# A change to a kernel

A Trainium2 kernel in raw Bass. Each change is traced through the code before it is run; then its result is given, and at the end why.

## The inputs

From the reference program:

~~~python
D_MODEL = 1024
BATCH = 1
SEQ = 256
DEPTH = 2
N_MIXERS = 2
N_EVEN = (DEPTH + 1) // 2
N_ODD = DEPTH // 2
NORM_EPS = 1e-6
RWKV_HEAD_DIM = 64
RWKV_HEADS = D_MODEL // RWKV_HEAD_DIM
LORA_DECAY = 64
LORA_AAA = 64
LORA_MV = 32
LORA_GATE = 160
LNX_EPS = 64e-5
N_SHIFT_MIX = 6
S5_GROUP = 16
S5_GROUPS = D_MODEL // S5_GROUP
S5_STATE = 64
S5_DT_MIN = 1e-3
S5_DT_MAX = 1e-1
S5_EIG_MAX = -1e-4
D_FF = 2816
N_EXPERTS = 8
TOP_K = 2
D_EXPERT = 3584
MOE_BLOCK = 256
kernel_name = 'rwkv7_s5_moe_hybrid'
~~~

The reference program's inputs, by name, type and shape:

~~~text
x: float32 [1, 256, 1024]
norm_mix: float32 [2, 1024]
norm_ffn: float32 [2, 1024]
final_norm: float32 [1024]
rwkv_mu: float32 [1, 6, 1024]
rwkv_w_rkv: float32 [1, 3, 1024, 1024]
rwkv_w0: float32 [1, 1024]
rwkv_w1: float32 [1, 1024, 64]
rwkv_w2: float32 [1, 64, 1024]
rwkv_a0: float32 [1, 1024]
rwkv_a1: float32 [1, 1024, 64]
rwkv_a2: float32 [1, 64, 1024]
rwkv_g1: float32 [1, 1024, 160]
rwkv_g2: float32 [1, 160, 1024]
rwkv_k_k: float32 [1, 1024]
rwkv_k_a: float32 [1, 1024]
rwkv_r_k: float32 [1, 16, 64]
rwkv_lnx_w: float32 [1, 1024]
rwkv_lnx_b: float32 [1, 1024]
rwkv_w_o: float32 [1, 1024, 1024]
rwkv_v0: float32 [0, 1024]
rwkv_v1: float32 [0, 1024, 32]
rwkv_v2: float32 [0, 32, 1024]
s5_lam_re: float32 [1, 64, 64]
s5_lam_im: float32 [1, 64, 64]
s5_log_step: float32 [1, 64]
s5_b_re: float32 [1, 64, 64, 16]
s5_b_im: float32 [1, 64, 64, 16]
s5_c_re: float32 [1, 64, 16, 64]
s5_c_im: float32 [1, 64, 16, 64]
s5_d: float32 [1, 1024]
s5_w_glu: float32 [1, 1024, 2048]
s5_b_glu: float32 [1, 2048]
ffn_gate: float32 [1, 1024, 2816]
ffn_up: float32 [1, 1024, 2816]
ffn_down: float32 [1, 2816, 1024]
moe_router: float32 [1, 1024, 8]
moe_gate: float32 [1, 8, 1024, 3584]
moe_up: float32 [1, 8, 1024, 3584]
moe_down: float32 [1, 8, 3584, 1024]
~~~

## The kernel

This version passes the check below. Parts that the changes do not touch are left out, as marked.

~~~python
from contextlib import ExitStack
import math
import numpy as np
import concourse.bass as bass
from concourse import mybir
F32 = mybir.dt.float32
I32 = mybir.dt.int32
U32 = mybir.dt.uint32
ALU = mybir.AluOpType
ACT = mybir.ActivationFunctionType
F32R = mybir.dt.float32r
AX_X = mybir.AxisListType.X
# ... lines 13 to 19 left out
CH = 64
# ... lines 21 to 33 left out
CHUNKS = T // STEP
FM = FE // P
NP = FM // 2
SLOTS = 96
STRIPS = SLOTS // 32
GROUPS = FM * STRIPS // 4
RA, RB = 7, 7
# ... lines 41 to 79 left out
def build(nc, xT, prm_d, con_d, wsq, wffn, wglu, wmoe, lora1_d, lora2_d, s5p_d, s5b_d, s5c_d, rout_d, out_d):
    with ExitStack() as ctx:
# ... lines 82 to 89 left out
        def S(name):
            if name not in names:
                names[name] = ctx.enter_context(nc.semaphore(name))
            return names[name]
# ... lines 94 to 140 left out
        WC = at("WC", [P, KC, 4], F32, off=r(116) * 1024)
# ... lines 142 to 198 left out
        SEL = at("SEL", [P, 2, SLOTS], F32, r(70))
        SELT = at("SELT", [SLOTS, T], F32R, r(71))
        MSG = at("MSG", [P, P], F32, r(104))
        MHF = at("MHF", [P, P], F32, off=r(104) * 1024 + 512)
        MHT = at("MHT", [P, RB * SLOTS], F32, r(105))
        XTOK = at("XTOK", [P, 2, D], F32, r(56))
        XGT = at("XGT", [P, KC, SLOTS], F32, r(64))
        OH = at("OH", [SLOTS, D], F32R, r(80))
        OL = at("OL", [SLOTS, D], F32R, r(84))
        OQ = at("OQ", [SLOTS, D // 4], F32, r(88))
# ... lines 209 to 213 left out
        GSL = at("GSL", [SLOTS, 1], F32, off=r(111) * 1024 + 384)
# ... lines 215 to 218 left out
        PS = ctx.enter_context(nc.psum_tensor("PS", [P, 8, 512], F32))
# ... lines 220 to 228 left out
        def flat(ap):
            return ap.rearrange("p a b -> p (a b)")
# ... lines 231 to 244 left out
        def pair_done(b, p):
            return b * GROUPS + 3 * (p // 2) + 2 + p % 2
# ... lines 247 to 254 left out
        SPREAD_BANK = {0: 3, 1: 3, 2: 4, 4: 0}
# ... lines 256 to 259 left out
        def spread_scale(n, chunks):
            first = SPREAD_BANK[n]
            return PS[:, first:first + 4, 0:QT].unsqueeze(1).to_broadcast([P, chunks, 4, QT])
        halves = (slice(0, KC // 2), slice(KC // 2, KC))
# ... lines 264 to 272 left out
        def _(sp):
            for n, h in enumerate(halves):
# ... lines 275 to 308 left out
            def load_block(b, ex, first=False):
                for p in range(NP + LAG):
                    if p < NP:
                        if p >= RA:
                            sp.wait_ge(S("m_gu"), pair_done(b, p - RA))
                        elif not first:
                            sp.wait_ge(S("m_gu"), pair_done(b - 1, p - RA + NP))
# ... lines 316 to 318 left out
                    if p >= LAG:
                        for i in (2 * (p - LAG), 2 * (p - LAG) + 1):
                            if not first or i >= RB:
# ... lines 322 to 339 left out
        def _(act):
# ... lines 341 to 348 left out
            for n, h in enumerate(halves):
# ... lines 350 to 352 left out
            for j in range(KC):
                if j == KC // 2:
                    root(0)
                act.activation(HNP[:, j, 1:T + 1], HT[:, j, :], ACT.Copy, scale=prm("mix0", j)).then_inc(S("x_gain"), 1)
            def project_out(m, part, dest):
                act.wait_ge(S("used"), 4 * m + part + 1)
                act.activation(flat(dest[:, 2 * part:2 * part + 2, :]), PS[:, part % 2, :], ACT.Copy)\
# ... lines 360 to 366 left out
            def weight_high(n):
# ... lines 368 to 372 left out
                for h in range(2):
                    cols = slice(h * D, (h + 1) * D)
                    act.activation(RHI[:, n % 2, cols], w[:, cols], ACT.Copy).then_inc(S("w_hi"), 1)
            def input_high(dest, src, ready):
                act.wait_ge(S("mixed"), ready)
                for h in halves:
                    act.activation(flat(dest[:, h, :]), flat(src[:, h, :]), ACT.Copy).then_inc(S("x_hi"), 1)
# ... lines 380 to 388 left out
            act.activation(TL[64:128, :], PS[64:128, 2, 0:T], ACT.Copy).then_inc(S("lora_act"), 1)
# ... lines 390 to 421 left out
            for g in range(NG):
                pair = slice(2 * g, 2 * g + 2)
                for n, dest in enumerate((VT, KT, BT)):
                    act.wait_ge(S("t_ps"), 4 * g + n + 1)
                    act.activation(dest[:, pair, :, :].rearrange("p a b c -> p (a b c)"), PS[:, 4 + n, :], ACT.Copy)\
                       .then_inc(S("t_sb"), 1)
                act.wait_ge(S("t_ps"), 4 * g + 4)
                act.activation(PA[g // 2][:, g % 2, :, 1, :], PS[:, 7, :].rearrange("p (a b) -> p a b", b=CH), ACT.Copy)\
                   .then_inc(S("t_sb"), 1)
            for g in range(NG):
                act.wait_ge(S("pv_ps"), g + 1)
                act.activation(PA[g // 2][:, g % 2, :, 0, :], PS[:, g % 2, :].rearrange("p (a b) -> p a b", b=CH), ACT.Copy)\
                   .then_inc(S("pv_sb"), 1)
            for m in range(4 * (LEVELS - 1)):
                act.wait_ge(S("y_ps"), m + 1)
                act.activation(flat(YS[:, m % 4]), PS[:, m % 2, :], ACT.Copy).then_inc(S("y_sb"), 1)
            for g in range(NG):
                act.wait_ge(S("ug_ps"), g + 1)
                act.activation(PA[g // 2][:, g % 2, 0:4, :, :].rearrange("p a b c -> p (a b c)"), PS[:, 0, :], ACT.Copy)\
                   .then_inc(S("ug_act"), 1)
            for c in range(3):
                act.wait_ge(S("c_ps"), c + 1)
                act.activation(flat(SS[:, c]), PS[:, 5 + c, :], ACT.Copy).then_inc(S("s_sb"), 1)
            for g in range(2):
                act.wait_ge(S("yt_ps"), g + 1)
                act.activation(flat(YY[:, 2 * g:2 * g + 2, :]), PS[:, Y_BANK[g], :], ACT.Copy).then_inc(S("yt_act"), 1)
# ... lines 448 to 453 left out
            def ffn_hi_a(t, h):
# ... lines 455 to 457 left out
                act.activation(WHI[:, (t + 1) % 2, cols], FRA[:, t % 2, cols], ACT.Copy).then_inc(S("f_ahi"), 1)
            def ffn_hi_b(t):
                act.wait_ge(S(f"fb_in{t % 2}"), 16 * (t // 2 + 1))
                act.activation(WHI[:, (t + 1) % 2, NARROW:WIDE], FRB[:, t % 2, :], ACT.Copy).then_inc(S("f_bhi"), 1)
            def output_high(n):
# ... lines 463 to 466 left out
                for h in range(2):
                    cols = slice(h * D, (h + 1) * D)
                    act.activation(WOH[n % 2][:, cols], w[:, cols], ACT.Copy).then_inc(S("w_hi"), 1)
            output_high(0)
            for g in range(NG):
                pair = slice(2 * g, 2 * g + 2)
                act.wait_ge(S("yg"), g + 1)
                act.activation(flat(T1H[:, pair, :]), flat(T1[:, pair, :]), ACT.Copy).then_inc(S("x_hi"), 1)
            output_high(1)
            for t in range(4):
# ... lines 477 to 480 left out
                for j in (2 * t, 2 * t + 1):
                    act.activation(HNF[:, j, :], HT[:, j, :], ACT.Copy, scale=prm("ffn0", j)).then_inc(S("x_gain"), 1)
# ... lines 483 to 488 left out
            for n in range(4):
                pair = slice(2 * n, 2 * n + 2)
                act.wait_ge(S("n_out"), 8 + 2 * (n + 1))
                act.activation(flat(FH[:, pair, :]), flat(HNF[:, pair, :]), ACT.Copy).then_inc(S("f_hi"), 1)
# ... lines 493 to 502 left out
            def expand(dest, src, m, scale=1.0):
                for h in range(2):
                    own = slice(h * STATES, (h + 1) * STATES)
                    act.activation(dest[own, m, :, 16 * h:16 * h + 16], src[own, m, :, :], ACT.Copy, scale=scale)\
                       .then_inc(S("blk"), 1)
            def turned_back(k, n):
# ... lines 509 to 511 left out
                act.activation(flat(BBT[k][:, n // 2, n % 2 * 4:n % 2 * 4 + 4, :]), PS[:, 3, :], ACT.Copy).then_inc(S("bt_sb"), 1)
            def tap_back(n):
                act.wait_ge(S("bb"), 10)
                act.wait_ge(S("bt_ps"), 4 + n + 1)
                act.activation(TAP[n][:, :, :, :].rearrange("p a b c -> p (a b c)"), PS[:, 3, :], ACT.Copy).then_inc(S("bt_sb"), 1)
# ... lines 517 to 521 left out
                    else:
                        turned_back(k, n + x)
            def between(t):
                if t in (1, 3, 4, 5):
                    n = (1, 3, 4, 5).index(t)
                    if n == 0:
                        act.wait_ge(S("zero"), 2)
                        act.wait_ge(S("c_in"), 32)
                    else:
                        act.wait_ge(S("bb"), 2 + 2 * n)
                    expand(CW[:, n], CD[n], 0)
                    expand(CW[:, n], CD[n], 1, -1.0)
                if t in (2, 7, 8, 10):
                    dest, src, ready = {2: (0, 1, 2), 7: (1, 2, 12), 8: (2, 1, 14), 10: (1, 2, 16)}[t]
                    act.wait_ge(S("bb"), ready)
                    if t in (7, 8):
                        act.wait_ge(S("bt_ps"), 6)
                    elif t == 10:
                        act.wait_ge(S("bt_ps"), TURNED[1] + 4)
                    for m in range(2):
                        expand(BK[dest], BD[src], m)
                if t == 9:
                    act.wait_ge(S("bb"), 10)
                    act.wait_ge(S("bt_ps"), 6)
                    expand(CW[:, STEP], CD[0], 0)
                    expand(CW[:, STEP], CD[0], 1, -1.0)
                if t in (16, 20):
                    n = (16, 20).index(t)
                    part = slice(NQ * n, NQ * n + NQ)
                    act.wait_ge(S("table"), NQ * (n + 1))
                    for x in (SIN, COS):
                        act.activation(flat(x[:, part, :]), flat(x[:, part, :]), ACT.Sin, scale=TWO_PI).then_inc(S("trig"), 1)
            for t in range(NFFN):
                act.wait_ge(S("f_ps"), t + 1)
                act.activation(FSG[:, t % 2, :], half(t % 3, 0), ACT.Silu).then_inc(S("f_silu"), 1)
                round_back(t, 0)
                if t + 2 < NFFN:
                    ffn_hi_a(t + 2, 0)
                act.wait_ge(S("f_mul"), t + 1)
                act.activation(FHH[:, t % 2, :], FHF[:, t % 2, :], ACT.Copy).then_inc(S("f_hh"), 1)
                if t + 2 < NFFN:
                    ffn_hi_a(t + 2, 1)
                if t + 1 < NFFN:
                    if t >= 1:
                        act.wait_ge(S("used"), NSQ + t)
                    ffn_hi_b(t + 1)
                round_back(t, 1)
                between(t)
            for g in range(NG):
                act.wait_ge(S("h_out"), 5 + g)
                square(2, SQ2, slice(2 * g, 2 * g + 2))
            root(2)
            for c in range(0, KC, 2):
                act.wait_ge(S("yq_ps"), c + 2)
                act.activation(flat(HN[:, c:c + 2, :]), PS[:, c // 2, :], ACT.Gelu_apprx_tanh).then_inc(S("s_y"), 1)
            for t in range(NGLU):
                act.wait_ge(S("glu_used"), t + 1)
                act.activation(GSG[:, t % 4, :], half(4 + t % 4, 1), ACT.Sigmoid, bias=prm("glu_b", t)).then_inc(S("g_sig"), 1)
                if t < NGLU - 1:
                    act.wait_ge(S("h_out"), 8 + t + 1)
                    square(3, SQG, slice(t, t + 1))
            act.activation(RT[:, 0, 14, 0:1], ones[:, 0:1], ACT.Sqrt)
            act.wait_ge(S("n_var"), SUMMED[3])
            act.activation(RT[:, :, 12, 0:1], RT[:, :, 12, 0:1], ACT.Sqrt).then_inc(S("n_std"), 1)
            act.wait_ge(S("t_rstd"), 1)
            for b in range(2):
                act.wait_ge(S("xt_ps"), b + 1)
                act.activation(XTOK[:, b, :], flat(PS[:, 1 + 3 * b:3 + 3 * b, :]), ACT.Copy, scale=RT[:, b, 13, 0:1])\
                   .then_inc(S("xt_sb"), 1)
            act.wait_ge(S("mask"), 2)
            act.activation(RT[:, :, 7, 0:1], RT[:, :, 6, 0:1], ACT.Exp).then_inc(S("gate_exp"), 1)
            def gate(b, g):
                act.wait_ge(S("m_gu"), b * GROUPS + g + 1)
                if g > 0 or not isinstance(b, int) or b > 0:
                    act.wait_ge(S("m_mul"), b * GROUPS + g)
# ... lines 597 to 603 stand in the diff
                for n in range(STRIPS):
                    act.activation(OQ[strip(n), :], flat(PS[:, 2:4, :])[96:128, n * 256:(n + 1) * 256], ACT.Copy).then_inc(S("o_q"), 1)
                act.wait_ge(S("o_q"), blocks * STRIPS)
# ... lines 607 to 622 stand in the diff
            act.wait_ge(S("meta"), 1)
            last_block = act.value_load(META[0:1, 0:1], min_val=NEXP - 1, max_val=NEXP - 1 + MORE)
            with act.Fori(NEXP - 2, last_block) as b:
                steps(b, False, False)
            steps(last_block, False, True)
            act.activation(NT[:, 0:1], ones[:, 0:1], ACT.Sqrt)
            for n, cols in enumerate((slice(512, 768), slice(0, 512))):
                act.wait_ge(S("end_ps"), n + 1)
                act.activation(OH[:, cols], flat(PS[:, 2:4, :])[0:SLOTS, cols], ACT.Copy, scale=GSL[:, 0:1]).then_inc(S("o_hi"), 1)
            act.wait_ge(S("o_q"), last_block * STRIPS + STRIPS)
            act.activation(OH[:, 768:D], OQ[:, :], ACT.Copy, scale=GSL[:, 0:1]).then_inc(S("o_hi"), 1)
            for n, h in enumerate(halves):
                act.wait_ge(S("h_moe"), 2 * last_block + n + 3)
                square(4, SQE, h)
            root(4)
        @block.tensor
        def _(pe):
            def norm_part(n, sq, part, start, stop, per=1):
                pe.wait_ge(S("sq"), (0, 2, 6, 10, 17)[n] + part + 1)
                one = ONE0[:, :] if n == 0 else ones
                for k in range(part * per, part * per + per):
                    for q in range(4):
                        mm = pe.matmul(PS[32 * q:32 * q + 32, SUM_BANK[n], 0:QT], one[:, 0:32], sq[:, k, q * QT:(q + 1) * QT],
                                       start=start and k == 0, stop=stop and k == KC - 1, skip_group_check=True)
                if stop:
                    mm.then_inc(S("n_sum"), 1)
            def spread_rows(n):
                pe.wait_ge(S("n_var"), SUMMED[n] + 1)
                for q in range(4):
                    rows = slice(32 * q, 32 * q + 32)
                    row = ROW0[rows, :] if n == 0 else CON[rows, C_SPR:C_SPR + P]
                    mm = pe.matmul(PS[:, SPREAD_BANK[n] + q, 0:QT], row, NT[rows, 0:QT], start=True, stop=True)
                mm.then_inc(S("n_sum"), 1)
            def norm(n, sq):
                norm_part(n, sq, 0, True, False, KC // 2)
                norm_part(n, sq, 1, False, True, KC // 2)
                spread_rows(n)
            pe.sem_inc(S("scat_ps"), 2)
            pe.wait_ge(S("padded"), 1)
            for n in range(10):
                pe.matmul(PS[:, 0, 0:P], ONE0[:, :], ONE0[:, :], start=True, stop=True)
            norm(0, XX)
            def products(outs, w, x):
                for h, out in enumerate(outs):
                    for k in range(KC):
                        mm = pe.matmul(out, w[:, h * D + k * P:h * D + (k + 1) * P], x[:, k, :], start=k == 0, stop=k == KC - 1)
                return mm
            def project(m, part, x):
                t = 4 * m + part
                w, landed, value = item(t)
                pe.wait_ge(landed, value)
                if t >= 2:
                    pe.wait_ge(S("sq_out"), t - 1)
                products((half(part % 2, 0), half(part % 2, 1)), w, x).then_inc(S("used"), 1)
            def project_split(n, xh, xl, input_at=None):
                t = SPLIT[n]
                if t >= 2:
                    pe.wait_ge(S("sq_out"), t - 1)
                for h in range(2):
                    pe.wait_ge(S("w_lo"), 2 * n + h + 1)
                    for k in range(KC):
                        if input_at is not None and h == 0 and k % 4 == 0:
                            pe.wait_ge(S("x_lo"), input_at + k // 4 + 1)
                        cols = slice(h * D + k * P, h * D + (k + 1) * P)
                        hi, lo = RHI[:, n % 2, cols], RLO[:, t % NRING, cols]
                        for m, (w, x) in enumerate(((hi, xh), (lo, xh), (hi, xl))):
                            mm = pe.matmul(half(t % 2, h), w, x[:, k, :], start=k == 0 and m == 0, stop=k == KC - 1 and m == 2)
                mm.then_inc(S("used"), 1)
            def lora_in(x, cols, out):
                for k in range(KC):
                    mm = pe.matmul(out, LORA1[:, k, cols[0]:cols[1]], x[:, k, :], start=k == 0, stop=k == KC - 1)
                return mm
            def lora_out(n):
                for j in range(4 * n, 4 * n + 4):
                    for rows, bank in ((slice(0, 64), 4), (slice(64, 128), 6)):
# ... lines 698 to 1028 left out
            def three(out, w, first, xh, xl, k_count, start, stop):
                mm = None
                for k in range(k_count):
                    cols = slice(first + k * P, first + (k + 1) * P)
# ... lines 1033 to 1061 left out
            def turn_round(k, n):
# ... lines 1063 to 1066 left out
                for c in range(4):
                    first = 4 * (n % 2 * 4 + c)
                    tr = pe.transpose(PS[:, 3, c * P:(c + 1) * P], flat(BK[(0, 1, 2, 1)[k]][:, n // 2, first:first + 4, :]), ident)
# ... lines 1070 to 1098 left out
            def drive(part):
                for cc in range(4):
# ... lines 1101 to 1103 left out
                    for m in range(2):
                        for i in range(STEP):
                            for q in range(NQ):
                                first = m * T + cc * CHUNKS
                                mm = pe.matmul(PS[:, 4 * part + q, first:first + CHUNKS], BBT[STEP - 1 - i][strip(q), m, c, :],
# ... lines 1109 to 1133 left out
            def glu_part(t, chunks, first):
                for h in range(2):
                    for k in chunks:
                        if t == 0 and h == 0:
                            pe.wait_ge(S("s_y"), k // 2 + 1)
                        mm = pe.matmul(half(4 + t % 4, h), GLUW[:, t, h * D + k * P:h * D + (k + 1) * P], HN[:, k, :],
                                       start=first and h == 0 and k == chunks[0], stop=k == KC - 1, skip_group_check=True)
# ... lines 1141 to 1177 left out
                    mm = glu_part(t, range(8), True)
                mm.then_inc(S("glu_used"), 1)
                if t > 0:
                    route_part(t - 1)
                    square_part(t - 1)
            def turn_tokens(b, chunks):
                for k in chunks:
                    tr = pe.transpose(PS[:, 1 + 3 * b + k // 4, k % 4 * P:(k % 4 + 1) * P], HG[:, k, b * P:(b + 1) * P], ident)
                return tr
            pe.wait_ge(S("g_mul"), 6)
            turn_tokens(0, range(KC - 1))
            route_part(NGLU - 1).then_inc(S("logits"), 1)
            square_part(NGLU - 1).then_inc(S("n_sum"), 1)
            turn_tokens(0, (KC - 1,)).then_inc(S("xt_ps"), 1)
            turn_tokens(1, range(KC)).then_inc(S("xt_ps"), 1)
            pe.wait_ge(S("mask"), 1)
            cum, m0, m1 = CON[:, C_CUM:C_CUM + P], RT[:, 0, 5, 0:8], RT[:, 1, 5, 0:8]
            pe.matmul(PS[:, 7, 0:16].rearrange("p (b e) -> p b e", b=2), cum, RT[:, :, 5, 0:8], start=True, stop=True,
                      skip_group_check=True)
            pe.matmul(PS[:, 7, 8:16], ones, m0, start=False, stop=True, skip_group_check=True).then_inc(S("logits"), 1)
            pe.matmul(PS[:, 0, 32:40], ones, m0, start=True, stop=False)
            pe.matmul(PS[:, 0, 32:40], ones, m1, start=False, stop=True).then_inc(S("logits"), 1)
            def gate_up(b, g):
                quad, r = divmod(g, 3)
                if r < 2:
                    pe.wait_ge(*rows_in(b, 2 * quad + r))
                for k in range(KC):
                    for a in range(4):
                        e, s = divmod(4 * r + a, STRIPS)
                        mm = pe.matmul(PS[strip(a), GU_BANK[r], 0:T], XGT[:, k, strip(s)],
                                       EXA[(2 * quad + e // 2) % RA][:, e % 2, k * T:(k + 1) * T], start=k == 0, stop=k == KC - 1,
                                       tile_position=(0, 32 * a), skip_group_check=True)
                mm.then_inc(S("m_gu"), 1)
            def down_region(i, r, start, stop):
                for a in range(4):
                    quarter, s = (r, a) if a < STRIPS else (STRIPS, r)
                    mm = pe.matmul(PS[strip(a), 2 + r // 2, r % 2 * 256:(r % 2 + 1) * 256],
                                   MHT[:, i % RB * SLOTS + 32 * s:i % RB * SLOTS + 32 * s + 32],
                                   EXB[i % RB][:, quarter * 256:(quarter + 1) * 256], start=start and r != 1, stop=stop,
                                   tile_position=(0, 32 * a), skip_group_check=True)
                return mm
            def down(b, i):
                pe.wait_ge(*down_in(b, i))
                for r in range(STRIPS):
                    mm = down_region(i, r, i == 0, i == FM - 1)
                mm.then_inc(S("m_used"), 1)
            def downs_after(b, g):
                pe.wait_ge(S("m_ht"), b * GROUPS + g + 2)
                quad, r = divmod(g, 3)
                for i in ((0,), (1,), (2, 3))[r]:
                    down(b, 4 * quad + i)
            def gather(b):
                pe.wait_ge(S("sel"), 3 * b + 2)
                for k in range(KC):
                    for n in range(2):
                        for a in range(4):
                            first = k * P + 32 * a
                            mm = pe.matmul(PS[strip(a), 5 + k // 4, k % 4 * SLOTS:(k % 4 + 1) * SLOTS], XTOK[:, n, first:first + 32],
                                           SEL[:, n, :], start=n == 0, stop=n == 1, tile_position=(0, 32 * a), skip_group_check=True)
                mm.then_inc(S("xg_ps"), 1)
            def slots_back(b):
                pe.wait_ge(S("sel"), 3 * b + 3)
                for n in range(2):
                    pe.transpose(PS[0:SLOTS, 7, n * P:(n + 1) * P], SEL[:, n, :], ident)
                for n in range(2):
                    mm = pe.matmul(PS[0:SLOTS, 7, T:T + 1], SEL[:, n, :], GCOL[:, n, :], start=n == 0, stop=n == 1,
                                   skip_group_check=True)
                mm.then_inc(S("selt_ps"), 1)
            def scatter(blocks, part):
                if part == 1:
                    pe.wait_ge(S("h_moe"), 2 * blocks + 1)
                for n in range(4 * part, 4 * part + 4):
                    out = half(5 + n // 2 % 2, n % 2)
                    pe.matmul(out, OH[:, n * P:(n + 1) * P], SELT[:, :], start=True, stop=False)
                    mm = pe.matmul(out, OL[:, n * P:(n + 1) * P], SELT[:, :], start=False, stop=True)
# ... lines 1253 to 1259 stand in the diff
                        if g == 2 and not first:
                            pe.wait_ge(S("o_lo"), 2 * b)
                            scatter(b, 0)
                        downs_after(b, g - 2)
                        if g == 3 and not first:
                            scatter(b, 1)
                    elif not first:
                        pe.wait_ge(S("m_ht"), b * GROUPS + g)
                        for i in ((FM - 3,), (FM - 2, FM - 1))[g]:
                            down(b - 1, i)
                    if g == 5:
                        slots_back(b)
                    if g == GROUPS - 4 and not last:
                        if not first:
                            pe.wait_ge(S("h_moe"), 2 * b + 2)
# ... lines 1275 to 1281 stand in the diff
            pe.wait_ge(S("meta"), 1)
            last_block = pe.value_load(META[0:1, 0:1], min_val=NEXP - 1, max_val=NEXP - 1 + MORE)
            with pe.Fori(NEXP - 2, last_block) as b:
                block(b, False, False)
            block(last_block, False, True)
            downs_after(last_block, GROUPS - 2)
            pe.wait_ge(S("m_ht"), last_block * GROUPS + GROUPS + 1)
            for i in (FM - 2, FM - 1):
                pe.wait_ge(*down_in(last_block, i))
            for regions in ((2,), (0, 1)):
                for r in regions:
                    for i in (FM - 2, FM - 1):
                        mm = down_region(i, r, False, i == FM - 1)
                mm.then_inc(S("end_ps"), 1)
            for part in range(2):
                pe.wait_ge(S("o_lo"), 2 * last_block + part + 1)
                for n in range(4 * part, 4 * part + 4):
                    out = half((5, 0)[part] + n // 2 % 2, n % 2)
                    pe.matmul(out, OH[:, n * P:(n + 1) * P], SELT[:, :], start=True, stop=False)
                    mm = pe.matmul(out, OL[:, n * P:(n + 1) * P], SELT[:, :], start=False, stop=True)
                mm.then_inc(S("scat_ps"), 1)
            norm(4, SQE)
        @block.vector
        def _(dve):
            link = chain(dve, "dve_chain")
            tt, ts, stt = dve.tensor_tensor, dve.tensor_scalar, dve.scalar_tensor_tensor
            banks0, banks4 = flat(PS[:, 0:4, :]), flat(PS[:, 4:8, :])
            def scale_of_tokens(n):
                dve.wait_ge(S("n_sum"), SUMMED[n])
                ts(NT[:, 0:QT], PS[:, SUM_BANK[n], 0:QT], 1.0 / D, NORM_EPS, ALU.mult, ALU.add).then_inc(S("n_var"), 1)
                dve.wait_ge(S("n_std"), n + 1)
                dve.reciprocal(NT[:, 0:QT], NT[:, 0:QT]).then_inc(S("n_var"), 1)
                dve.wait_ge(S("n_sum"), SUMMED[n] + 1)
            dve.sem_inc(S("h_moe"), 2)
            dve.sem_inc(S("m_ht"), 1)
            dve.memset(ONE0[:, :], 1.0).then_inc(S("padded"), 1)
            link(dve.memset(HNP[:, :, 0:1], 0.0))
            for n in range(1, 4):
                dve.memset(TG[32 * n:32 * n + 32, 1, :], 0.0).then_inc(S("padded"), 1)
            link(dve.memset(ROW0[:, :], 0.0))
            for q in range(4):
                link(dve.memset(ROW0[32 * q:32 * q + 1, :], 1.0))
            scale_of_tokens(0)
            dve.wait_ge(S("const_in"), 16)
            for g in range(NG):
                pair = slice(2 * g, 2 * g + 2)
                dve.wait_ge(S("x_gain"), 2 * g + 2)
                tt(by_quarter(HNP[:, pair, 1:T + 1]), by_quarter(HNP[:, pair, 1:T + 1]), spread_scale(0, 2), ALU.mult)\
                    .then_inc(S("n_out"), 2)
                dve.wait_ge(S("n_out"), 2 * g + 2)
                tt(XX[:, pair, :], HNP[:, pair, 0:T], HNP[:, pair, 1:T + 1], ALU.subtract).then_inc(S("xx"), 1)
                dve.wait_ge(S("xx"), g + 1)
                for j in range(2 * g, 2 * g + 2):
                    stt(XK[:, j, :], XX[:, j, :], prm("mu1", j), HNP[:, j, 1:T + 1], ALU.mult, ALU.add)\
                        .then_inc(S("mixed"), 1)
            def mix(m, dest):
                for j in range(KC):
                    stt(dest[:, j, :], XX[:, j, :], prm(f"mu{m}", j), HNP[:, j, 1:T + 1], ALU.mult, ALU.add)\
                        .then_inc(S("mixed"), 1)
            def states(g):
                pair = slice(2 * g, 2 * g + 2)
                dve.wait_ge(S("g_ps"), g + 1)
                tt(GB[:, :, pair, :], PS[:, 2:4, 0:P].rearrange("p c (j t) -> p c j t", j=2), DW[:, :, pair, :], ALU.add)                    .then_inc(S("gb_sb"), 1)
                tt(RGS[:, pair, 0:2, :], PS[:, 2, P:3 * P].rearrange("p (j c t) -> p j c t", j=2, c=2), AR[:, pair, :, 1, 0, :],
                   ALU.add).then_inc(S("rg_sb"), 1)
                tt(RGS[:, pair, 2, :], PS[:, 3, P:2 * P].rearrange("p (j t) -> p j t", j=2), AR[:, pair, 1, 1, 1, :],
                   ALU.add).then_inc(S("rg_sb"), 1)
            def gated(g):
                pair = slice(2 * g, 2 * g + 2)
                gate = PS[:, G_BANK[g], :].rearrange("p (u t) -> p u t", u=2)
                dve.wait_ge(S("gate_ps"), (2, 3, 4, 1)[g])
                gain = PRM[:, PARAMS.index("ln_w") * KC + 2 * g:PARAMS.index("ln_w") * KC + 2 * g + 2]
                tt(GG[:, pair, :], gate, gain.unsqueeze(2).to_broadcast([P, 2, T]), ALU.mult).then_inc(S("gated"), 1)
                tt(T3[:, pair, :], T3[:, pair, :], gate, ALU.mult).then_inc(S("gated"), 1)
            mix(3, XW)
# ... lines 1357 to 1367 left out
            def input_low(dest, src, high, first):
                for n, h in enumerate(halves):
                    dve.wait_ge(S("x_hi"), first + n + 1)
# ... lines 1371 to 1412 left out
            for g in range(NG):
# ... lines 1414 to 1416 left out
                last = WC[:, pair, :].rearrange("p u c -> p (u c)").unsqueeze(2).to_broadcast([P, 8, CH])
# ... lines 1418 to 1426 left out
                tt(tokens(SG), tokens(AG), last, ALU.mult)
                tt(tokens(WD), tokens(KQ), last, ALU.mult).then_inc(S("hat"), 1)
# ... lines 1429 to 1704 left out
            tt(SQG[:, NGLU - 1, :], HT[:, NGLU - 1, :], HT[:, NGLU - 1, :], ALU.mult).then_inc(S("hg"), 1)
            both = lambda n, w=8: RT[:, :, n, 0:w]
            wide = lambda n, c=0: RT[:, :, n, c:c + 1].to_broadcast([P, 2, 8])
            iota8 = CON[:, C_E8:C_E8 + 8].unsqueeze(1).to_broadcast([P, 2, 8])
            iota1 = CON[:, C_TOK:C_TOK + SLOTS]
            dve.wait_ge(S("logits"), 1)
            link(dve.tensor_copy(both(0), PS[:, 0, 0:16].rearrange("p (b e) -> p b e", b=2)))
            for b in range(2):
                link(dve.max(RT[:, b, 1, 0:8], RT[:, b, 0, 0:8]))
            dve.wait_ge(S("n_sum"), SUMMED[3])
            ts(both(12, 1), PS[:, 3, 0:2].rearrange("p (b e) -> p b e", b=2), 1.0 / D, NORM_EPS, ALU.mult, ALU.add)\
                .then_inc(S("n_var"), 1)
            for b in range(2):
                link(dve.max_index(IDX[:, b, :], RT[:, b, 1, 0:8], RT[:, b, 0, 0:8]))
            link(dve.tensor_copy(both(2), IDX[:, :, :]))
            dve.wait_ge(S("n_std"), 4)
            dve.reciprocal(both(13, 1), both(12, 1)).then_inc(S("t_rstd"), 1)
            link(tt(both(3), iota8, wide(2, 0), ALU.is_equal))
            link(tt(both(4), iota8, wide(2, 1), ALU.is_equal))
            tt(both(5), both(3), both(4), ALU.add).then_inc(S("mask"), 1)
            link(tt(both(6, 1), RT[:, :, 1, 1:2], both(1, 1), ALU.subtract))
            dve.wait_ge(S("t_rstd"), 1)
            tt(both(6, 1), both(6, 1), both(13, 1), ALU.mult).then_inc(S("mask"), 1)
            dve.wait_ge(S("mask"), 1)
            dve.wait_ge(S("logits"), 2)
            link(stt(POS[:, :, 0:8], PS[:, 7, 0:16].rearrange("p (b e) -> p b e", b=2), 1.0, both(5), ALU.add, ALU.mult))
            def slots(col):
                for n in range(2):
                    ts(SEL[:, n, :], iota1, POS[:, n, bass.ds(col, 1)], None, ALU.is_equal).then_inc(S("sel"), 1)
            def slot_gates(col):
                dve.tensor_copy(GCOL[:, :, :], GAT[:, :, bass.ds(col, 1)]).then_inc(S("sel"), 1)
            slots(0)
            over, rank, pick = OV[0:1, 0:2, :], OV[0:1, 2:4, :], OV[0:1, 4:6, :]
            dve.wait_ge(S("logits"), 3)
            ts(OV[0:1, 0, :], PS[0:1, 0, 32:40], float(SLOTS), None, ALU.is_gt).then_inc(S("pos"), 1)
            ts(OV[0:1, 1, :], PS[0:1, 0, 32:40], float(2 * SLOTS), None, ALU.is_gt).then_inc(S("pos"), 1)
            for n in (1, 2):
                link(ts(POS[:, :, 8 * n:8 * n + 8], POS[:, :, 0:8], -float(n * SLOTS), None, ALU.add))
            dve.wait_ge(S("gate_exp"), 1)
            link(ts(both(8, 1), both(7, 1), 1.0, None, ALU.add))
            link(dve.reciprocal(both(8, 1), both(8, 1)))
            link(tt(both(9, 1), both(8, 1), both(7, 1), ALU.mult))
            link(tt(both(10), both(3), wide(8), ALU.mult))
            link(tt(both(11), both(4), wide(9), ALU.mult))
            link(tt(GAT[:, :, 0:8], both(10), both(11), ALU.add))
            for n in (1, 2):
                link(dve.tensor_copy(GAT[:, :, 8 * n:8 * n + 8], GAT[:, :, 0:8]))
            slot_gates(0)
            def blocks_in_order():
                wide_row = lambda x: x.rearrange("p a b -> p (a b)")
                experts = CON[0:1, C_E8:C_E8 + 8].unsqueeze(1).to_broadcast([1, 2, 8])
                link(dve.tensor_tensor_scan(wide_row(rank), CON[0:1, C_ONE:C_ONE + 16], wide_row(over), 0.0, ALU.mult, ALU.add))
                link(tt(rank, rank, over, ALU.mult))
                link(dve.tensor_reduce(OV[0:1, 8, 0:1], wide_row(over), AX_X, ALU.add))
                link(ts(OV[0:1, 8, 0:1], OV[0:1, 8, 0:1], float(NEXP - 1), None, ALU.add))
                for k in range(MORE):
                    link(ts(wide_row(pick), wide_row(rank), float(k + 1), None, ALU.is_equal))
                    link(tt(OV[0:1, 6:8, :], pick, experts, ALU.mult))
                    link(dve.tensor_reduce(OV[0:1, 9, k:k + 1], wide_row(OV[0:1, 6:8, :]), AX_X, ALU.add))
                    link(tt(wide_row(pick), wide_row(pick), CON[0:1, C_TOK + 7:C_TOK + 23], ALU.mult))
                    link(dve.tensor_reduce(OV[0:1, 10, k:k + 1], wide_row(pick), AX_X, ALU.add))
                link(dve.tensor_copy(META[0:1, 0:1], OV[0:1, 8, 0:1]))
                link(dve.tensor_copy(META[0:1, 1:9], CON[0:1, C_E8:C_E8 + 8]))
                link(dve.tensor_copy(META[0:1, 9:9 + MORE], OV[0:1, 9, 0:MORE]))
                link(dve.tensor_copy(META[0:1, 14:22], CON[0:1, C_E8:C_E8 + 8]))
                dve.tensor_copy(META[0:1, 22:22 + MORE], OV[0:1, 10, 0:MORE]).then_inc(S("meta"), 1)
            def product(b, g):
                dve.wait_ge(S("m_silu"), b * GROUPS + g + 1)
                if g > 0 or not isinstance(b, int) or b > 0:
                    dve.wait_ge(S("m_ht"), b * GROUPS + g + 1)
                tt(MHF[:, :], MSG[:, :], PS[:, GU_BANK[g % 3], P:2 * P], ALU.mult).then_inc(S("m_mul"), 1)
                dve.wait_ge(S("m_mul"), b * GROUPS + g + 1)
                for a in range(4):
                    first = (4 * g + a) % (RB * STRIPS) * 32
# ... lines 1779 to 1787 stand in the diff
                dve.wait_ge(S("o_hi"), 2 * blocks)
                stt(OL[:, 0:768], flat(PS[:, 2:4, :])[0:SLOTS, 0:768], GSL[:, 0:1], OH[:, 0:768].bitcast(F32), ALU.mult, ALU.subtract)\
                    .then_inc(S("o_lo"), 1)
                dve.wait_ge(S("o_hi"), 2 * blocks + 1)
                stt(OL[:, 768:D], OQ[:, :], GSL[:, 0:1], OH[:, 768:D].bitcast(F32), ALU.mult, ALU.subtract).then_inc(S("o_lo"), 1)
            def add(blocks, part):
                h = halves[part]
                dve.wait_ge(S("scat_ps"), 2 * blocks + 1 + part)
                tt(flat(HT[:, h, :]), flat(HT[:, h, :]), flat(PS[:, 5:7, :]), ALU.add).then_inc(S("h_moe"), 1)
            def steps(b, first, last):
                for g in range(GROUPS):
                    product(b, g)
                    if g == 1 and not first:
                        out_low(b)
                    if g in (2, 3) and not first:
                        add(b, g - 2)
                    if g == 5:
                        dve.wait_ge(S("selt"), b + 1)
                        dve.tensor_copy(GSL[:, :], PS[0:SLOTS, 7, T:T + 1]).then_inc(S("gsl"), 1)
                    if g == 8 and not last:
                        dve.wait_ge(S("gsl"), b + 1)
                        col = b + 1 if isinstance(b, int) else \
                            dve.value_load(META[0:1, bass.ds(b + 15, 1)], min_val=0, max_val=3 * NEXP - 1)
                        slots(col)
                        slot_gates(col)
# ... lines 1813 to 1822 stand in the diff
            dve.wait_ge(S("meta"), 1)
            last_block = dve.value_load(META[0:1, 0:1], min_val=NEXP - 1, max_val=NEXP - 1 + MORE)
            with dve.Fori(NEXP - 2, last_block) as b:
                steps(b, False, False)
            steps(last_block, False, True)
            def low_of(cols):
                return stt(OL[:, cols], flat(PS[:, 2:4, :])[0:SLOTS, cols], GSL[:, 0:1], OH[:, cols].bitcast(F32), ALU.mult, ALU.subtract)
            dve.wait_ge(S("end_ps"), 1)
            last_quarter(2)
            dve.wait_ge(S("o_hi"), 2 * last_block + 2)
            low_of(slice(512, 768))
            dve.wait_ge(S("end_ps"), 2)
            last_quarter(0)
            last_quarter(1)
            dve.wait_ge(S("o_hi"), 2 * last_block + 3)
            low_of(slice(0, 512)).then_inc(S("o_lo"), 1)
            dve.wait_ge(S("o_hi"), 2 * last_block + 4)
            stt(OL[:, 768:D], OQ[:, :], GSL[:, 0:1], OH[:, 768:D].bitcast(F32), ALU.mult, ALU.subtract).then_inc(S("o_lo"), 1)
            for n, h in enumerate(halves):
                dve.wait_ge(S("scat_ps"), 2 * last_block + 3 + n)
                bank = (5, 0)[n]
                tt(flat(HT[:, h, :]), flat(HT[:, h, :]), flat(PS[:, bank:bank + 2, :]), ALU.add).then_inc(S("h_moe"), 1)
            scale_of_tokens(4)
            for g in range(NG):
                pair = slice(2 * g, 2 * g + 2)
                dve.wait_ge(S("end_g"), g // 2 + 1)
                tt(by_quarter(HN[:, pair, :]), by_quarter(HN[:, pair, :]), spread_scale(4, 2), ALU.mult).then_inc(S("n_out"), 2)
        @block.gpsimd
        def _(pool):
            tt = pool.tensor_tensor
            pool.wait_ge(S("tables_in"), 16)
            eye = CON[:, C_EYE:C_EYE + CH].unsqueeze(1).to_broadcast([P, KC, CH])
            pool.wait_ge(S("hat"), NG)
            pool.wait_ge(S("used"), 12)
            for c in range(2):
                tt(DW[:, c], eye, WC[:, :, c + 1].unsqueeze(2).to_broadcast([P, KC, CH]), ALU.mult).then_inc(S("dw"), 1)
            for l in range(LEVELS):
                mask = CON[:, C_LVL + l * CH:C_LVL + (l + 1) * CH].unsqueeze(1).to_broadcast([P, 8, CH])
                for g in range(NG):
                    if l == 0:
                        pool.wait_ge(S("m_sb"), 4 * g + 2)
                        pool.wait_ge(S("t_ps"), 4 * g + 4)
                    elif l == 2:
                        pool.wait_ge(S("z_ps"), g + 1)
                    elif l > 2:
                        pool.wait_ge(S("y_ps"), 4 * (l - 3) + g + 1)
                    tt(LT[l % 2][:, g], MB[:, 0, g], mask, ALU.mult).then_inc(S("lt"), 1)
            pool.wait_ge(S("yg"), 4)
            pool.dma_start(S5P[:, :, :], s5p_d).then_inc(S("s5_in"), 16)
            for m in range(2):
                pool.dma_start(BD[0][:, m].rearrange("p a b -> p (a b)"), s5b_d[m]).then_inc(S("b_in"), 16)
            for m in range(2):
                pool.dma_start(CD[0][:, m].rearrange("p a b -> p (a b)"), s5c_d[m]).then_inc(S("c_in"), 16)
            pool.wait_ge(S("used"), NSQ)
            pool.memset(CW[:, :, :, :, :].rearrange("p a b c d -> p (a b c d)"), 0.0).then_inc(S("zero"), 1)
            pool.memset(BK2[:, :, :, :].rearrange("p a b c -> p (a b c)"), 0.0).then_inc(S("zero"), 1)
            pool.wait_ge(S("trig"), 4)
            pool.wait_ge(S("used"), NSQ + NFFN)
            for n in range(2 * NQ):
                v, q = n % 2, n % NQ
                pool.wait_ge(S("s_g"), 2 * n + 2)
                if n > 0:
                    pool.wait_ge(S("s_prod"), 4 * n)
                for x, trig in ((SPC, COS), (SPS, SIN)):
                    tt(x[:, :, :], SGS[:, v, :, :], trig[:, n:n + 1, :].to_broadcast([P, 2, T]), ALU.mult).then_inc(S("s_prod"), 1)
                if n >= NQ:
                    pool.wait_ge(S("yq_ps"), 4)
                pool.wait_ge(S("s_prod"), 4 * n + 2)
                tt(PQ[:, q, 0, :], SPC[:, 0, :], SPS[:, 1, :], ALU.subtract).then_inc(S("s_prod"), 1)
                tt(PQ[:, q, 1, :], SPS[:, 0, :], SPC[:, 1, :], ALU.add).then_inc(S("s_prod"), 1)
            gain = PARAMS.index("final") * KC
            pool.wait_ge(S("meta"), 1)
            last_block = pool.value_load(META[0:1, 0:1], min_val=NEXP - 1, max_val=NEXP - 1 + MORE)
            for n, h in enumerate(halves):
                pool.wait_ge(S("h_moe"), 2 * last_block + n + 3)
# ... lines 1898 to 1949 left out
~~~

## The check

Each version is built for the chip and then run in the instruction-level simulator with its race detector on. The run must end, and the outputs must be finite and agree with the reference within bounds. A version can fail by a data race, a semaphore race, a deadlock, NaN or inf, wrong values, a read of memory that it has not written, or a refusal by the build. The simulator fills memory that was never written with NaN and refuses most reads of bytes that still belong to an earlier tile.

## Change 1, to the kernel above

~~~diff
--- before.py
+++ after.py
@@ -597,7 +597,7 @@
                 act.activation(MSG[:, :], PS[:, GU_BANK[g % 3], 0:P], ACT.Silu).then_inc(S("m_silu"), 1)
             def gathered(b):
                 act.wait_ge(S("xg_ps"), b + 1)
-                act.activation(flat(XGT[:, halves[1], :]), PS[:, 6, 0:4 * SLOTS], ACT.Copy).then_inc(S("xg_act"), 1)
+                act.activation(XGT[:, :, :].rearrange("p (a k) s -> p a (k s)", a=2), PS[:, 5:7, 0:4 * SLOTS], ACT.Copy).then_inc(S("xg_act"), 1)
             def out_high(blocks):
                 act.wait_ge(S("m_used"), blocks * FM)
                 act.activation(OH[:, 0:768], flat(PS[:, 2:4, :])[0:SLOTS, 0:768], ACT.Copy, scale=GSL[:, 0:1]).then_inc(S("o_hi"), 1)
@@ -607,16 +607,16 @@
                 act.activation(OH[:, 768:D], OQ[:, :], ACT.Copy, scale=GSL[:, 0:1]).then_inc(S("o_hi"), 1)
             def steps(b, first, last):
                 for g in range(GROUPS):
+                    if g == GROUPS - 1 and not last:
+                        act.wait_ge(S("m_gu"), b * GROUPS + GROUPS)
+                        gathered(b + 1)
                     gate(b, g)
                     if g == 1 and not first:
                         out_high(b)
-                    if g == GROUPS - 1 and not last:
-                        gathered(b + 1)
                     if g == 5:
                         act.wait_ge(S("selt_ps"), b + 1)
                         act.activation(SELT[:, :], PS[0:SLOTS, 7, 0:T], ACT.Copy).then_inc(S("selt"), 1)
-            act.wait_ge(S("xg_ps"), 1)
-            act.activation(flat(XGT[:, halves[1], :]), PS[:, 6, 0:4 * SLOTS], ACT.Copy).then_inc(S("xg_act"), 1)
+            gathered(0)
             steps(0, True, False)
             for b in range(1, NEXP - 2):
                 steps(b, False, False)
@@ -1253,7 +1253,6 @@
                 mm.then_inc(S("scat_ps"), 1)
             def block(b, first, last):
                 pe.wait_ge(S("xg_act"), 1 if first else b + 1)
-                pe.wait_ge(S("xg_dve"), 1 if first else b + 1)
                 for g in range(GROUPS):
                     gate_up(b, g)
                     if g >= 2:
@@ -1275,7 +1274,7 @@
                         gather(b + 1)
             pe.wait_ge(S("xt_sb"), 2)
             gather(0)
-            pe.wait_ge(S("pos"), 1)
+            pe.wait_ge(S("pos"), 2)
             block(0, True, False)
             for b in range(1, NEXP - 2):
                 block(b, False, False)
@@ -1779,9 +1778,6 @@
                     for q in range(4):
                         tr = dve.transpose(MHT[strip(q), first:first + 32], MHF[strip(a), strip(q)])
                 tr.then_inc(S("m_ht"), 1)
-            def gathered(b):
-                dve.wait_ge(S("xg_ps"), b + 1)
-                dve.tensor_copy(flat(XGT[:, halves[0], :]), PS[:, 5, 0:4 * SLOTS]).then_inc(S("xg_dve"), 1)
             def last_quarter(n):
                 dve.tensor_copy(OQ[strip(n), :], flat(PS[:, 2:4, :])[96:128, n * 256:(n + 1) * 256]).then_inc(S("o_q"), 1)
             def out_low(blocks):
@@ -1813,10 +1809,6 @@
                     if g == 9 and first:
                         dve.wait_ge(S("pos"), 2)
                         blocks_in_order()
-                    if g == GROUPS - 1 and not last:
-                        gathered(b + 1)
-            dve.wait_ge(S("xg_ps"), 1)
-            dve.tensor_copy(flat(XGT[:, halves[0], :]), PS[:, 5, 0:4 * SLOTS]).then_inc(S("xg_dve"), 1)
             steps(0, True, False)
             for b in range(1, NEXP - 2):
                 steps(b, False, False)
~~~

### Trace

1. The diff in order.
 - ACT `gathered`: one activation replaces the half-width one. It reads `PS[:, 5:7, 0:4 * SLOTS]` and writes all of `XGT`, with one `xg_act` increment.
 - ACT `steps`: `gathered(b + 1)` moves ahead of `gate(b, GROUPS - 1)`, behind a new wait on `m_gu`.
 - ACT prologue: two inline lines become `gathered(0)`.
 - PE `block`: the `xg_dve` wait goes.
 - PE before block 0: the `pos` wait goes from 1 to 2.
 - DVE: `gathered`, its call in `steps` and the two prologue lines go, and with them the DVE waits on `xg_ps`.

2. Constants. D_EXPERT = 3584 gives FM = 28, taking FE as D_EXPERT; NP = 14, STRIPS = 3, GROUPS = 28*3/4 = 21, T = 256, KC = 8.

3. Operand shapes. `XGT` is [128, 8, 96]; `"p (a k) s -> p a (k s)"` with a=2 gives [128, 2, 384], and k and s merge because they are contiguous. The source is [128, 2, 384] from banks 5 and 6. `gather` writes chunk k to bank `5 + k // 4` at column `k % 4 * 96`, so a = k//4 and the column match element by element. ACT may read PSUM, the Trainium skill (Advanced Engine Details) says one instruction may read several banks, and the output is fp32 in SBUF. Legal and equal in value.

4. Does the new ACT wait close the overwrite of `XGT` while `gate_up(b, ...)` still reads it? `m_gu` rises by one per `gate_up`, so b*21+21 means group 20 of block b has finished; matmuls complete in program order by the Trainium skill's TensorE page. b=0: 21; b=3: 84; symbolic b: the expression `gate(b, 20)` already uses. All reads of the old `XGT` have then ended, both halves included.

5. Can that wait deadlock? `gate_up(b, 20)` needs PE to pass g=19, whose `downs_after(b, 17)` waits `m_ht` at b*21+19. The initial increment supplies 1, so 18 products (0 to 17) suffice, and ACT has run gates up to 19 by then. `xg_ps` b+2 comes from `gather(b + 1)` at g=17, which needs `sel` 3b+5, given by DVE at g=8, and `h_moe` 2b+2, given at g=3. PE at g=20 waits `m_ht` b*21+20, products 0 to 18, which do not need gate 20. No cycle.

6. Counts of `xg_act`: `gathered(0)` gives 1; `block(0)` waits 1. Steps b gives b+2; `block(b + 1)` waits b+2. The last block runs no `gathered`, and its predecessor gave last_block+1, the value waited for. Correct through the Fori.

7. What did the `xg_dve` wait also order? Block b+1 used to begin only after DVE had passed `product(b, 20)`. Now `gate_up(b + 1, 0)` can start while gate 20 and product 20 are pending. It writes `GU_BANK[0]`, last read by product 18; PE passed `m_ht` b*21+20 at g=20, so 19 products are complete. `gate_up(b + 1, 1)` writes the bank of group 19: PE at g=0 waits `m_ht` (b+1)*21, which is 20 products. `gate_up(b + 1, 2)` writes the bank of group 20: at g=1 the wait is (b+1)*21+1, all 21 products. Each product follows its gate's `m_silu`, so ACT's read is covered as well. The `GU_BANK` values are not printed; this rests on three distinct banks clear of 2, 3, 5, 6 and 7.

8. The downs of the earlier block. At g=0, i=25 uses strips 75 to 77, groups 18 and 19: 20 products cover them. At g=1, i=26 and 27 use strips 78 to 83, groups 19 and 20: 21 products cover them.

9. Is the `MHT` ring of 21 strips still safe? `product(b + 1, 0)` writes strips 84 to 87 over 63 to 66, i = 21 and 22. It follows `gate_up(b + 1, 0)`, issued after `downs_after(b, 18)`, i = 24. For `product(b + 1, 2)`, strips 71 to 74 give i up to 24, also done. This order never used `xg_dve`.

10. DVE lost its `xg_ps` wait. Could `slots(col)` at g=8 of block b+1 overwrite `SEL` while `gather(b + 1)` reads it? At g=5 DVE waits `selt` b+2, set by ACT after `selt_ps`, set by PE's `slots_back(b + 1)`, later than that gather and also the reader of `GCOL`. In block 0 the same chain with `selt` 1 covers `gather(0)`.

11. Banks 5 and 6. `scatter(b, 0)` in block b writes them after the block's `xg_act` wait, so after ACT's read of both. `add` waits `scat_ps`, later still. While ACT reads, PE writes only gate and down banks. `gather(b + 1)` waits `h_moe` 2b+2, both adds finished.

12. The prologue: bank 0. DVE reads `PS[0:1, 0, 32:40]` twice, each with a `pos` increment. Formerly `xg_dve` followed both reads in DVE order; with that gone, a wait of 1 would leave the second read open against a gate matmul into bank 0. `pos` 2 covers both, and the only printed increments are these two. DVE reaches them after `logits` 3, which PE issued before `gather(0)`; no cycle.

13. Among the other DVE PSUM reads before block 0: bank 7 for `POS` is linked before `slots(0)`, whose `sel` PE waits for. Bank 3 for `n_var` precedes `n_std`, the reciprocal and `mask` 1. Banks 1, 2, 4 and 5 for `XTOK` close with `xt_sb` 2.

14. First write of `XGT` half 0 now comes from ACT. Who used these bytes before? ACT waits `xg_ps` 1, behind PE's wait on `sel` 2, behind DVE's linked chain. DVE's steps between `slots(0)` and the old copy touch only `OV`, `POS`, `GAT`, `GCOL` and `RT`. Half 1 was already written by ACT under this same chain. Earlier tenants at r(64) are in lines left out.

15. Any other user of `xg_dve`? None is printed; left-out lines cannot be judged.

16. Weighing: no step found a fault. The riskiest new access is ACT's write of all of `XGT` ahead of gate 20, closed by `act.wait_ge(S("m_gu"), b * GROUPS + GROUPS)`; the next is bank 0 at block 0, closed by `pe.wait_ge(S("pos"), 2)`. The forecast is a pass.

Verdict before the run: it passes the check (chance of passing: 88 in 100).

### Result

The version passed the check. It also gave the right result on a Trainium2 chip.

## Why change 1 passed

A near version failed with a data race:

~~~text
PsumBankConflict: PSUM bank conflict (core 0): PE WRITE(PS) and the earlier DVE READ(PS) both use PSUM bank 0, partitions 0-31, and nothing orders them: the earlier instruction is DVE instruction #674 and engine PE is only synchronized with DVE instructions through #673.
Prior Instruction I-19039 : DVE TensorScalarPtr out=[dt.float32@OV_193_set+8:[[112, 1], [1, 8]]] in=[dt.float32@PS_set+32:[[4096, 1], [1, 8]], 192] op0=AluOpType.is_gt reverse0=False op1=AluOpType.bypass reverse1=False apply_transpose=False is_tensor_scalar_addr=False is_scalar_tensor_tensor=False is_tensor_tensor_scan=False negate_second_output=False  update:S[pos]++1
[cut]
~~~

From that version to this one:

~~~diff
--- before.py
+++ after.py
@@ -1275,5 +1275,5 @@
             pe.wait_ge(S("xt_sb"), 2)
             gather(0)
-            pe.wait_ge(S("pos"), 1)
+            pe.wait_ge(S("pos"), 2)
             block(0, True, False)
             for b in range(1, NEXP - 2):
~~~

The riskiest spot is the start of block 0. DVE reads `PS[0:1, 0, 32:40]` in bank 0 twice, each read ending in `.then_inc(S("pos"), 1)`. In the old kernel `pe.wait_ge(S("pos"), 1)` covered only the first. The second was covered by `pe.wait_ge(S("xg_dve"), 1 if first else b + 1)`, whose increment came from a DVE copy queued behind both reads. The change removes that copy and that wait, so `pe.wait_ge(S("pos"), 2)` must order the second read.

The near version differs from this one in that line alone, with 1 for 2. Its message names DVE #674, whose output `OV_193_set+8` is the second `OV` row and whose update is `S[pos]++1`; PE is synchronized only through #673. The PE instruction is cut off; it is likely a `gate_up` matmul of block 0, but which group's cannot be told, since `GU_BANK` is not printed.

The rule is in the message and on the Trainium skill's PSUM page: two engines must not access one bank in the same 32-partition quadrant at the same time, whatever the columns. The near version on a chip: not run.

The other new risk, ACT overwriting all of `XGT` before gate 20, is closed by `act.wait_ge(S("m_gu"), b * GROUPS + GROUPS)`.

The trace in hindsight. The forecast was right. Step 12 decided it, naming the access that the near version's message shows.

Step 5, "ACT has run gates up to 19 by then": `m_ht` at b*21+19 proves gates only to 17; 18 and 19 can run, so no cycle follows.
Step 13 lists "Banks 1, 2, 4 and 5 for `XTOK`" under DVE reads; ACT reads them.
Step 14, "touch only `OV`, `POS`, `GAT`, `GCOL` and `RT`": those steps also read PSUM bank 0, as step 12 had said.

Step 2 took FE as D_EXPERT, step 7 assumed `GU_BANK`, and steps 14 and 15 left earlier tenants of `XGT` and unseen users of `xg_dve` open. The pass shows no fault from these in the simulator, and the chip run gave the right result.

To carry over. When a change removes a cross-engine wait, list every earlier access on the signalling engine that its queue order covered, and check that a remaining wait counts up to the last of them, PSUM reads by bank and quadrant included.
